# A change to a kernel

A Trainium2 kernel in Tile. Each change is traced through the code before it is run; then its result is given, and at the end why.

## The inputs

From the reference program:

~~~python
D_MODEL = 1024
BATCH = 1
SEQ = 1024
DEPTH = 2
GLA_HEADS = 4
GLA_DK = 32
GLA_DV = 64
GLA_RANK = 16
GLA_GATE_TEMP = 16.0
DIFF_HEADS = 4
DIFF_HD = 64
DIFF_DV = 2 * DIFF_HD
HGRN_HEADS = 4
HGRN_DK = 64
HGRN_DV = 64
CHUNK = 16
Q_BLOCK = 128
ROPE_THETA = 10000.0
EPS = 1e-6
F_FLOOR = 1e-30
GLA_W = GLA_HEADS * GLA_DV
DIFF_W = DIFF_HEADS * DIFF_DV
HGRN_W = HGRN_HEADS * HGRN_DV
MIX_W = GLA_W + DIFF_W + HGRN_W
IN_SIZES = (
    GLA_HEADS * GLA_DK, GLA_HEADS * GLA_DK, GLA_W, GLA_W, GLA_RANK, GLA_RANK,
    DIFF_HEADS * 2 * DIFF_HD, DIFF_HEADS * 2 * DIFF_HD, DIFF_W, DIFF_W,
    HGRN_HEADS * HGRN_DK, HGRN_HEADS * HGRN_DK, HGRN_HEADS * HGRN_DK, HGRN_W, HGRN_W,
)
IN_W = sum(IN_SIZES)
DEPTH_2 = 1
GRID_W = 64
CTX_LEN = 256
NA_HEADS = 8
NA_HEAD_DIM = 64
NA_WIDTH = NA_HEADS * NA_HEAD_DIM
NA_KH = 8
NA_KW = 16
DN_HEADS = 8
DN_DK = 64
DN_DV = 64
DN_QK_W = DN_HEADS * DN_DK
DN_WIDTH = DN_HEADS * DN_DV
DN_CONV_W = 2 * DN_QK_W + DN_WIDTH
DN_CHUNK = 64
def setup_inputs(seed=0):
    out = dict(first_inputs(seed))
    for name, value in second_inputs(seed + 1).items():
        if name != "x":
            out[name + "_2"] = value
    return out
def setup_inputs(seed=0):
    import zlib
    import numpy as np
    out = dict(_drawn_inputs(seed))
    spreads = {}
    factors = {'gla_ba_fwd': 2.727,
     'gla_ba_bwd': 2.929,
     'ctx_2': 8.0,
     'c_ctx_2': 4.718,
     'mod_b_2': 8.0,
     'norm_w_2': 8.0,
     'na_q_norm_2': 8.0,
     'na_k_norm_2': 8.0,
     'na_rpb_2': 8.0,
     'dn_A_log_2': 5.317,
     'dn_norm_w_2': 8.0,
     'w_o_na_2': 3.209}
    for name, (base, spread) in spreads.items():
        noise = np.random.default_rng([zlib.crc32(name.encode()), seed]).standard_normal(out[name].shape)
        drawn = base * np.exp(spread * noise) if base else spread * noise
        out[name] = jnp.asarray(drawn.astype(out[name].dtype))
    for name, factor in factors.items():
        out[name] = (out[name] * factor).astype(out[name].dtype)
    return out
~~~

## The kernel

This version passes the check below. Parts that the changes do not touch are left out, as marked.

~~~python
import math
from contextlib import ExitStack
import numpy as np
import concourse.bass as bass
import concourse.tile as tile
from concourse import mybir
F32 = mybir.dt.float32
F32R = mybir.dt.float32r
U8 = mybir.dt.uint8
AF = mybir.ActivationFunctionType
ALU = mybir.AluOpType
AX = mybir.AxisListType
PSUM = bass.MemoryType.PSUM
DRAM = bass.MemoryType.DRAM
P = 128
T = 1024
D = 1024
KT = D // P
NT = T // P
EPS = 1e-6
DEPTH = 2
def constants():
# ... lines 23 to 27 left out
    for h in (2, 4, 8, 16):
        m.append(((s // (2 * h)) == (t // (2 * h))) & ((s // h) != (t // h)))
# ... lines 30 to 43 left out
    same = (j // 64) == (i // 64)
# ... lines 45 to 53 left out
    c["r2row"] = np.stack([cos[:16], sin[:16]], 0).reshape(-1).copy()
    c["r2col"] = np.stack([np.concatenate([cos, cos], 0), np.concatenate([sin, sin], 0)], 1).copy()
# ... lines 56 to 58 left out
def host_layout(inp):
# ... lines 60 to 63 left out
    for cb, kbs in ((0, (0, 1)), (3, (2, 3, 4)), (7, (6, 7))):
        qr, qc = q[:, None] // 8, q[:, None] % 8 + cb * 8
        kk = np.arange(P * len(kbs))[None, :]
        kr, kc = (kk % P) // 8, kk % 8 + kbs[0] * 8 + (kk // P) * 8
        r0 = np.clip(qr - 4, 0, 8)
        c0 = np.clip(qc - 8, 0, 48)
        ok = (kr >= r0) & (kr < r0 + 8) & (kc >= c0) & (kc < c0 + 16)
        idx = np.where(ok, np.clip(kr - qr + 7, 0, 14) * 31 + np.clip(kc - qc + 15, 0, 30), 15 * 31)
        out.append(flat[:, idx])
# ... lines 73 to 79 left out
    def __init__(self, pool, bufs, default=1, others={}):
        self.pool, self.bufs, self.default, self.others = pool, bufs, default, others
    def tile(self, shape, dt, tag, name, bufs=None):
        if tag in self.others:
            pool, tag = self.others[tag]
            return pool.tile(shape, dt, tag, name)
        return self.pool.tile(shape, dt, tag=tag, name=name, bufs=bufs or self.bufs.get(tag, self.default))
class Filler:
    def __init__(self, tc, low=0):
        self.tc, self.low = tc, low
        self.q, self.done, self.credit = [], {}, 0.0
    def add(self, name, gen):
        self.q.append((name, gen))
    def first(self, name, gen):
        self.q.insert(0, (name, gen))
    def step(self):
        name, gen = self.q[0]
        try:
            return next(gen)
# ... lines 99 to 102 left out
    def us(self, t, k=None):
        self.credit += t
        self.tc.cur_priority += self.low
        if k is not None:
# ... lines 107 to 109 left out
        self.tc.cur_priority -= self.low
        if k is not None:
            k.after = None
    def need(self, name):
        while name not in self.done:
            assert self.q, name
            self.step()
        return self.done[name]
# ... lines 118 to 120 left out
def split(k, raw, H, L, leng=None):
    nc = k.nc
    nc.scalar.copy(H, raw)
    (leng or nc.vector).tensor_tensor(L, raw, H.bitcast(F32), ALU.subtract)
class Weights:
    def __init__(self, k, src, n, slots=None, leng=None):
        nc = k.nc
        self.n = n
        per = min(KT, 512 // n)
        self.per = per if slots is None else 2 * per
        self.H, self.L = [], []
        for i in range(0, KT, per):
            raw = k.wp.tile([P, per, n], F32, tag="wr", name="wr")
            nc.sync.dma_start(raw, src[i * P:(i + per) * P, :].rearrange("(k p) n -> p k n", p=P))
            o = i % self.per
            if o == 0:
                for x, tag in ((self.H, "wH"), (self.L, "wL")):
                    if slots is None:
                        x.append(k.wp.tile([P, per, n], F32R, tag=tag, name=tag))
                    else:
                        x.append(k.dn.tile([P, 2 * per, n], F32R, tag=next(slots), name=tag))
            H, L = self.H[-1][:, o:o + per], self.L[-1][:, o:o + per]
            split(k, raw, H, L, leng)
    def part(self, kt):
        i, j = divmod(kt, self.per)
        return self.H[i][:, j, :], self.L[i][:, j, :]
def held(k, inst):
    if k.after is not None:
        info = mybir.DependencyInfo(mybir.DependencyClass.NoSync, mybir.DependencyReason.DATA)
        k.tc.add_manual_dep(inst.ins, k.after.ins.name, info, reason="filler keeps its place")
class Burst:
    AHEAD = 100000
    def __init__(self, k):
        self.k, self.first = k, None
    def __enter__(self):
        return self
    def __call__(self, inst):
        if self.first is None:
            self.first = inst
            self.k.tc.cur_priority -= self.AHEAD
        else:
            info = mybir.DependencyInfo(mybir.DependencyClass.NoSync, mybir.DependencyReason.DATA)
            self.k.tc.add_manual_dep(inst.ins, self.first.ins.name, info, reason="a burst stays in one piece")
        self.k.mark = inst
    def __exit__(self, *_):
        if self.first is not None:
            self.k.tc.cur_priority += self.AHEAD
CHUNK = 4
def accumulate(k, ps, terms):
    cost = 0.0
    for i, (x, y) in enumerate(terms):
# ... lines 172 to 178 left out
def now(gen):
    while True:
        try:
            next(gen)
        except StopIteration as e:
            return e.value
def proj_cm(k, W, c0, m, half):
    ps = k.pj.tile([P, 512], F32, tag="pj", name="pj")
    terms = []
    for kt in range(KT):
        wh, wl = W.part(kt)
        hh, hl = k.hH[half][:, kt, :], k.hL[half][:, kt, :]
        terms += [(x[:, c0:c0 + m], y) for x, y in ((wh, hh), (wh, hl), (wl, hh))]
    yield from accumulate(k, ps[:m, :], terms)
    return ps
def proj_tm(k, W, tt):
    ps = k.pj.tile([P, 512], F32, tag="pj", name="pj")
    half, o = divmod(tt, 4)
    terms = []
    for kt in range(KT):
        wh, wl = W.part(kt)
        hh = k.hH[half][:, kt, o * P:(o + 1) * P]
        hl = k.hL[half][:, kt, o * P:(o + 1) * P]
        terms += [(hh, wh), (hh, wl), (hl, wh)]
    yield from accumulate(k, ps[:, :W.n], terms)
    return ps
def rstd_of(k, ssq, n, scale, pool, tag):
    nc = k.nc
    r = pool.tile([P, n], F32, tag=tag, name=tag)
    nc.gpsimd.tensor_scalar(r, ssq, scale, EPS, ALU.mult, ALU.add)
    nc.gpsimd.tensor_tensor(r, r, k.mhalf[:, :n], ALU.pow)
    return r
def transpose_split(k, src, half, o):
    nc = k.nc
    for g in range(2):
        ps = k.sm.tile([P, 512], F32, tag="sm", name="tps")
        for j in range(4):
            c = g * 4 + j
            nc.tensor.transpose(ps[:, j * P:(j + 1) * P], src[:, c * P:(c + 1) * P], k.ident)
        pv = ps.rearrange("p (j t) -> p j t", j=4)
        H = k.hH[half][:, g * 4:g * 4 + 4, o * P:(o + 1) * P]
# ... lines 220 to 236 stand in the diff
    return t
def col(k, src, pool, tag):
    t = pool.tile([P, 1], F32, tag=tag, name=tag)
    k.nc.sync.dma_start(t, src.rearrange("(p o) -> p o", o=1))
    return t
def gate_tm(k, W, tt):
    nc = k.nc
    ps = yield from proj_tm(k, W, tt)
    th = k.st.tile([P, 256], F32, tag="th", name="th", bufs=1)
    nc.scalar.activation(th, ps[:, :256], AF.Tanh, scale=0.5)
    sg = k.wk.tile([P, 256], F32, tag="sg", name="sg")
    nc.vector.scalar_tensor_tensor(sg, th, 1.0, ps[:, :256], ALU.add, ALU.mult)
    return sg
def scan_levels(k, nh, q, kf, kb, A, S):
    nc = k.nc
    dk = P // nh
    B = k.wk.tile([P, T], F32, tag="be", name="B")
    E = k.wk.tile([P, T], F32, tag="be", name="E")
# ... lines 255 to 266 left out
    at = [[k.wk.tile([P, 2, 4, P], F32, tag="at", name="at") for _ in range(nh // 2)] for _ in range(2)]
    for half in range(2):
# ... lines 269 to 276 left out
        banks = [k.big.tile([P, 2, 4, P], F32, tag="big", name="psb") for _ in range(nh // 2)]
        with Burst(k) as burst:
            for c in range(4):
                for r, kk in ((1, K1), (0, K0)):
                    for h in reversed(range(nh)):
# ... lines 282 to 285 left out
                        burst(nc.tensor.matmul(pv[:, r, :], kk[rows, c * P:(c + 1) * P], qv[:, r, :], start=True, stop=True))
        for i, ps in enumerate(banks):
            nc.scalar.copy(at[half][i].rearrange("p h c (i r) -> p (h c) r i", r=2),
# ... lines 289 to 291 left out
    for li, h in enumerate((2, 4, 8, 16, 32, 64)):
        for half in range(2):
# ... lines 294 to 302 left out
            banks = [k.big.tile([P, 2, 4, P], F32, tag="big", name="psl") for _ in range(nh // 2)]
# ... lines 304 to 309 left out
            for i, ps in enumerate(banks):
                dst = at[half][i].rearrange("p h c t -> p (h c) t")
                src = ps.rearrange("p h c t -> p (h c) t")
                if h >= 32:
                    for o in range(0, P, h):
                        x = o ^ h
                        nc.scalar.copy(dst[o:o + h, :, x:x + h], src[o:o + h, :, x:x + h])
# ... lines 317 to 320 left out
    return dict(nh=nh, q=q, kf=kf, kb=kb, A=A, S=S, B=B, E=E, at=at)
def scan_finish(k, c, v, vc0, y_out):
    nc = k.nc
    nh, q, kf, kb, A, S, B, E, at = (c[x] for x in ("nh", "q", "kf", "kb", "A", "S", "B", "E", "at"))
# ... lines 325 to 332 left out
    U = k.wk.tile([P, 2, 8, 64], F32, tag="U", name="U")
    for half in range(2):
        for d, src in ((0, B), (1, E)):
# ... lines 336 to 340 left out
            nc.scalar.copy(kT, ps)
# ... lines 342 to 348 left out
            nc.scalar.copy(U[:, d, half * 4:half * 4 + 4, :], pu)
# ... lines 350 to 356 left out
    for c in range(8):
        po = k.sm.tile([P, 512], F32, tag="sm", name="po")
        first = True
        for d, qh, i in ((0, A, c - 1), (1, S, c + 1)):
# ... lines 361 to 365 left out
            nc.tensor.matmul(po[:, :w], qh[:, c * P:(c + 1) * P], bd, start=first, stop=False)
            first = False
        for h in range(nh):
            k.mark = nc.tensor.matmul(po[:, h * 64:(h + 1) * 64], at[c // 4][h // 2][:, h % 2, c % 4, :],
# ... lines 370 to 372 left out
def head_norm_gate(k, po, w, sg, tt, y0):
    nc = k.nc
    nh = w // 64
    sq = k.st.tile([P, 256], F32, tag="sq", name="sq", bufs=1)
    nc.scalar.activation(sq[:, :w], po[:, :w], AF.Square)
    ss = k.st.tile([P, 4], F32, tag="ss4", name="ss4")
    nc.vector.tensor_reduce(ss[:, :nh], sq[:, :w].rearrange("p (h e) -> p h e", h=nh), axis=AX.X, op=ALU.add)
    r = rstd_of(k, ss[:, :nh], nh, 1.0 / 64, k.st, "rs4")
    y = k.wk.tile([P, 256], F32, tag="y", name="y")
    nc.vector.tensor_tensor(y[:, :w], po[:, :w], sg, ALU.mult)
    yv = y[:, :w].rearrange("p (h e) -> p h e", h=nh)
    nc.vector.tensor_tensor(yv, yv, r.unsqueeze(2).to_broadcast([P, nh, 64]), ALU.mult)
    nc.sync.dma_start(k.ydram[tt][:, y0:y0 + w], y[:, :w])
RATE = {"pre": 25.6, "gla": 4.95, "fin": 1.09, "hgrn": 2.53, "diff": (2.53, 1.36, 0.8), "low": 300}
EARLY = 100
def layer(k, l, xin, xout):
    nc = k.nc
    a = k.a
# ... lines 391 to 410 stand in the diff
        out = []
        for i, f in enumerate(fs):
            t = k.wk.tile([P, T], F32, tag="in", name="cmt")
# ... lines 414 to 419 stand in the diff
        per = 1 if tag == "v" else 4
        v = []
        for tt in range(NT):
            if tt % per == 0:
                t = k.wk.tile([P, per, 256], F32, tag=tag, name="v")
            ps = yield from proj_tm(k, W, tt)
            nc.scalar.copy(t[:, tt % per, :], ps[:, :256])
            v.append(t[:, tt % per, :])
        return v
    def gates(c0):
        W = Weights(k, w_in[:, c0:c0 + 256], 256)
        g = []
        for tt in range(NT):
            g.append((yield from gate_tm(k, W, tt)))
        return g
    def gla_gates():
        wa = k.wk.tile([32, 2, P], F32, tag="wa", name="wa")
        nc.gpsimd.memset(wa, 0.0)
        nc.sync.dma_start(wa[0:16, 0, :], a["gla_wa2_fwd"][l])
        nc.sync.dma_start(wa[16:32, 1, :], a["gla_wa2_bwd"][l])
# ... lines 440 to 447 stand in the diff
            f = k.wk.tile([P, T], F32, tag="in", name="f")
            e = k.wk.tile([P, T], F32, tag="be", name="fe")
            for half in range(2):
                hs = slice(half * 512, half * 512 + 512)
                ps = k.sm.tile([P, 512], F32, tag="sm", name="z")
                nc.tensor.matmul(ps, wa[:, d, :], aT[:, hs], start=True, stop=True)
                nc.scalar.activation(e[:, hs], ps, AF.Abs, bias=ba)
                nc.vector.tensor_scalar(f[:, hs], ps, ba, 0.0, ALU.add, ALU.min)
            fs.append((f, e))
        for f, e in fs:
            nc.scalar.activation(e, e, AF.Exp, scale=-1.0)
        for f, e in fs:
            nc.scalar.activation(e, e, AF.Ln, bias=1.0)
        for f, e in fs:
            nc.vector.tensor_tensor(f, f, e, ALU.subtract)
            nc.scalar.activation(f, f, AF.Exp, scale=1.0 / 16)
        return [f for f, e in fs]
    def hgrn_gate(t, base):
        c1, nc1, c0 = k.lbc[:, l, 0, t:t + 1], k.lbc[:, l, 1, t:t + 1], k.lbc[:, l, 2, t:t + 1]
        W = Weights(k, w_in[:, base + t * P:base + t * P + P], P)
        f = k.wk.tile([P, T], F32, tag="in", name="f")
        kx = k.wk.tile([P, T], F32, tag="in", name="kx")
        for half in range(2):
            hs = slice(half * 512, half * 512 + 512)
            ps = yield from proj_cm(k, W, 0, P, half)
            nc.scalar.activation(f[:, hs], ps, AF.Tanh, scale=0.5)
        nc.vector.tensor_scalar(kx, f, nc1, c1, ALU.mult, ALU.add)
        nc.vector.tensor_scalar(f, f, c1, c0, ALU.mult, ALU.add)
# ... lines 476 to 483 stand in the diff
        F.add(f"hq{t}", cm_tile(2848 + t * P, P, [copy]))
    for t in range(2):
        F.add(f"hf{t}", hgrn_gate(t, 3104))
        F.add(f"hb{t}", hgrn_gate(t, 3360))
        if t == 0:
            F.add("hv", values(3616))
            F.add("hg", gates(3872))
    for pair in range(2):
        F.add(f"d{2 * pair}", diff_prep(k, 2 * pair, w_in))
        F.add(f"dv{pair}", values(1824 + pair * 256, ("at", "v")[pair]))
        F.add(f"dg{pair}", gates(2336 + pair * 256))
        F.add(f"d{2 * pair + 1}", diff_prep(k, 2 * pair + 1, w_in))
    def run(gen, us):
        while True:
            try:
                next(gen)
            except StopIteration as e:
                return e.value
            F.us(us, k)
    def beside(gen, other):
        for i, x in enumerate(gen):
# ... lines 505 to 512 stand in the diff
        nc.sync.dma_start(k.rsin, a["rsin"])
    k.nwc = norm_columns(k, l)
    F.us(RATE["pre"])
    sc = run(scan_levels(k, 4, q, kk, kk, fs[0], fs[1]), RATE["gla"])
    v, sg = F.need("gv"), F.need("gg")
    run(scan_finish(k, sc, v, 0, lambda c, po: head_norm_gate(k, po, 256, sg[c], c, 0)), RATE["fin"])
    for t in range(2):
        o = t * P
        q = F.need(f"hq{t}")[0]
        ff, kf = F.need(f"hf{t}")
        fb, kb = F.need(f"hb{t}")
        sc = run(scan_levels(k, 2, q, kf, kb, ff, fb), RATE["hgrn"])
        v, sg = F.need("hv"), F.need("hg")
        run(scan_finish(k, sc, v, o, lambda c, po: head_norm_gate(k, po, P, sg[c][:, o:o + P], c, 768 + o)), RATE["fin"])
    mods = (x for i in range(3) for x in mod_chunk(k, l * 3 + i))
    for hd in range(4):
        stk = F.need(f"d{hd}")
        v, sg = F.need(f"dv{hd // 2}"), F.need(f"dg{hd // 2}")
        att = diff_attend(k, l, hd, stk, v, (hd % 2) * P, sg)
        if hd < 3:
            run(beside(att, mods), RATE["diff"][hd])
            continue
        for _ in mods:
            pass
        if l == DEPTH - 1:
            for _ in context_norm(k):
                pass
        F.drain()
        out = output(k, l, xin, xout)
        next(out)
        for i, _ in enumerate(att):
            if i > 2 and i % 3 == 2:
                next(out)
        early = context(k) if l == DEPTH - 1 else iter(())
        for _ in out:
            pass
        k.tc.cur_priority -= EARLY
        for _ in early:
            pass
        k.tc.cur_priority += EARLY
def output(k, l, xin, xout):
    nc = k.nc
    a = k.a
    wH = [k.hp.tile([P, KT, 512], F32R, tag="hH", name="woH") for _ in range(2)]
    wL = [k.hp.tile([P, KT, 512], F32R, tag="hL", name="woL") for _ in range(2)]
    w = a["w_out"][l].rearrange("(k p) n -> p k n", p=P)
    for hf in range(2):
        for kt in range(0, KT, 2):
            src = k.wk.tile([P, 2, 512], F32, tag="at", name="wor")
            nc.sync.dma_start(src, w[:, kt:kt + 2, hf * 512:hf * 512 + 512])
            for i in range(2):
                H, w_ = wH[hf][:, kt + i, :], k.nwc[kt + i]
                nc.scalar.activation(H, src[:, i, :], AF.Copy, scale=w_)
                nc.vector.scalar_tensor_tensor(wL[hf][:, kt + i, :], src[:, i, :], w_, H.bitcast(F32), ALU.mult, ALU.subtract)
    row = row_bcast(k, a["norm_post"][l], D, k.wk, "U" if l == DEPTH - 1 else "in")
    nxt = row_bcast(k, a["norm_pre"][l + 1], D, k.wk, "U") if l < DEPTH - 1 else None
    k.xh = [k.dp.tile([P, D], F32, tag=f"xh{l}_{t}", name=f"xh{l}_{t}") for t in range(NT)]
    yield
    for tt in range(NT):
        y = k.wk.tile([P, D], F32, tag="at", name="yt")
        nc.sync.dma_start(y, k.ydram[tt])
        x = k.wk.tile([P, D], F32, tag="at", name="xr")
        nc.sync.dma_start(x, xin(tt))
        yH = k.wk.tile([P, KT, P], F32R, tag="in", name="yH")
        yL = k.wk.tile([P, KT, P], F32R, tag="in", name="yL")
        for g in range(2):
# ... lines 579 to 583 left out
            nc.scalar.copy(yH[:, g * 4:g * 4 + 4, :], pv)
            nc.vector.tensor_tensor(yL[:, g * 4:g * 4 + 4, :], pv, yH[:, g * 4:g * 4 + 4, :].bitcast(F32), ALU.subtract)
        o = k.wk.tile([P, D], F32, tag="in", name="o")
        ss = k.st.tile([P, 2], F32, tag="ss2", name="ss2")
        for hf in range(2):
            hs = slice(hf * 512, hf * 512 + 512)
            ps = k.pj.tile([P, 512], F32, tag="pj", name="pout")
# ... lines 591 to 595 left out
            jk = k.wk.tile([P, 512], F32, tag="pr", name="jk")
            nc.scalar.copy(o[:, hs], ps)
            nc.scalar.activation(jk, ps, AF.Square, accum_out=ss[:, hf:hf + 1])
        s1 = k.st.tile([P, 1], F32, tag="ss", name="ss")
        nc.vector.tensor_tensor(s1, ss[:, 0:1], ss[:, 1:2], ALU.add)
        r = rstd_of(k, s1, 1, 1.0 / D, k.st, "rs")
        nc.vector.scalar_tensor_tensor(o, o, r, row, ALU.mult, ALU.mult)
        nc.vector.tensor_tensor(o, o, x, ALU.add)
        nc.sync.dma_start(xout(tt), o)
        hs = [slice(i * 512, i * 512 + 512) for i in range(2)]
        xh = [k.wk.tile([P, 512], F32, tag="tmp", name="xh") for _ in range(2)]
        s2 = k.st.tile([P, 2], F32, tag="ss2", name="ss2")
        for i in range(2):
            nc.scalar.activation(xh[i], o[:, hs[i]], AF.Square, accum_out=s2[:, i:i + 1])
        s1 = k.st.tile([P, 1], F32, tag="ss", name="ss")
        nc.vector.tensor_tensor(s1, s2[:, 0:1], s2[:, 1:2], ALU.add)
        r = rstd_of(k, s1, 1, 1.0 / D, k.st, "rs")
        for i in range(2):
            if nxt is None:
                nc.vector.tensor_scalar_mul(xh[i], o[:, hs[i]], r)
            else:
                nc.vector.scalar_tensor_tensor(xh[i], o[:, hs[i]], r, nxt[:, hs[i]], ALU.mult, ALU.mult)
            nc.sync.dma_start(k.xh[tt][:, hs[i]], xh[i])
        yield
def diff_prep(k, hd, w_in):
    nc = k.nc
    Wq = Weights(k, w_in[:, 800 + hd * P:928 + hd * P], P)
    Wk = Weights(k, w_in[:, 1312 + hd * P:1440 + hd * P], P)
    stk = {}
    for nm, W in (("q", Wq), ("k", Wk)):
        s0 = k.wk.tile([P, T], F32R, tag="in", name=nm + "0")
        s1 = k.wk.tile([P, T], F32R, tag="in", name=nm + "1")
        for half in range(2):
            hs = slice(half * 512, half * 512 + 512)
            ps = yield from proj_cm(k, W, 0, P, half)
            raw = k.wk.tile([P, 512], F32, tag="pr", name="raw")
            xs = k.wk.tile([P, 512], F32, tag="pr", name="xs")
            nc.scalar.activation(raw, ps, AF.Copy, scale=0.125 if nm == "q" else 1.0)
# ... lines 634 to 639 left out
            nc.scalar.copy(s0[0:64, hs], raw[0:64, :])
            nc.scalar.copy(s1[64:128, hs], raw[64:128, :])
# ... lines 642 to 645 left out
    for c in range(2):
# ... lines 647 to 649 left out
        sw.append(s)
    return stk["q"], stk["k"], sw
def diff_attend(k, l, hd, stks, v, vc0, sg):
    nc = k.nc
    sq_, sk, sw = stks
    for qt in range(NT):
        qs = slice(qt * P, qt * P + P)
        ps_, Z = [], []
        for c in range(2):
# ... lines 659 to 667 left out
            nc.scalar.activation(p, ps, AF.Exp, bias=nm, accum_out=z)
            ps_.append(p)
            Z.append(z)
# ... lines 671 to 679 left out
        wT = k.wk.tile([P, KT, P], F32, tag="at", name="wT")
        for g in range(2):
# ... lines 682 to 685 left out
            nc.scalar.copy(wT[:, g * 4:g * 4 + 4, :], pt.rearrange("p (j t) -> p j t", j=4))
# ... lines 687 to 691 left out
        ss = k.st.tile([P, 1], F32, tag="ss", name="ss")
        nc.scalar.activation(sq[:, :P], po[:, :P], AF.Square, scale=rz[:, 0:1], accum_out=ss)
        r = rstd_of(k, ss, 1, 1.0 / P, k.st, "rs")
# ... lines 695 to 702 left out
    cp = k.cp
    a = k.a
    k.lvlmask = cp.tile([P, 4, P], U8, tag="lvlmask", name="lvlmask")
    lm = k.wk.tile([P, 4, P], F32, tag="be", name="lm")
# ... lines 707 to 752 left out
    t = k.cp.tile([P, 3], F32, tag="nwc", name="nwc")
# ... lines 754 to 760 left out
def program(tc, a, out):
    nc = tc.nc
    k = K(tc, a)
    with ExitStack() as ctx:
        gp = ctx.enter_context(tc.tile_pool(name="gp", bufs=1))
        dp = ctx.enter_context(tc.tile_pool(name="dp", bufs=1, space=DRAM))
# ... lines 767 to 773 left out
        k.gate_d = dp.tile([1, D], F32, tag="gate_d", name="gate_d")
        last = dp.tile([T, D], F32, tag="xlast", name="xlast")
        k.xfull = last
        xs = [[last[t * P:(t + 1) * P, :] if l == DEPTH - 1 else dp.tile([P, D], F32, tag=f"x{l}_{t}", name=f"x{l}_{t}") for t in range(NT)] for l in range(DEPTH)]
        x0 = a["x"][0]
        xin = lambda tt: x0[tt * P:(tt + 1) * P, :]
        k.wp = TagPool(ctx.enter_context(tc.tile_pool(name="wp", bufs=1)), {"wr": 2, "wH": 4, "wL": 4})
        k.st = TagPool(ctx.enter_context(tc.tile_pool(name="st", bufs=1)), {"th": 2, "sq": 2}, 4)
        k.pj = TagPool(ctx.enter_context(tc.tile_pool(name="pj", bufs=1, space=PSUM)), {"pj": 2})
        k.sm = TagPool(ctx.enter_context(tc.tile_pool(name="sm", bufs=1, space=PSUM)), {"sm": 2})
        k.shared = TagPool(ctx.enter_context(tc.tile_pool(name="wk", bufs=1)), {"in": 10, "be": 3})
        k.dn = TagPool(None, {"kt": 3, "kT": 2, "v": 2, "sys": 2, "rr": 2, "vd": 2, "vn": 2},
                       others=dict({t: (k.shared, "in") for t in ("qd", "A", "M", "Tm")}, cv=(k.shared, "be")))
        with ExitStack() as c2:
            k.hp = c2.enter_context(tc.tile_pool(name="hp", bufs=2))
            k.wk = TagPool(c2.enter_context(tc.tile_pool(name="wl", bufs=1)),
                           {"tmp": 4, "at": 4, "pr": 2, "v": 9, "sg": 8, "y": 2, "bd": 2, "wa": 1},
                           others={t: (k.shared, t) for t in ("in", "be")})
            k.big = TagPool(c2.enter_context(tc.tile_pool(name="big", bufs=2, space=PSUM)), {"big": 2})
            cp = k.cp = c2.enter_context(tc.tile_pool(name="cp", bufs=1))
            for l in range(DEPTH):
                k.ydram = [dp.tile([P, D], F32, tag=f"y{l}_{t}", name=f"y{l}_{t}") for t in range(NT)]
                x_l = xs[l]
                xout = lambda tt, x_l=x_l: x_l[tt]
                layer(k, l, xin, xout)
                xin = xout
        k.wk = None
        second_block(k, ctx, out)
def mod_prepare(k, cp):
# ... lines 803 to 807 left out
    nc.scalar.activation(th, k.sc, AF.Tanh, scale=0.5)
# ... lines 809 to 814 left out
def mod_chunk(k, j):
    nc = k.nc
    n = 256 if j < 4 else 512
    for c0 in range(j * 512, j * 512 + 512, n):
        acc = k.wk.tile([P, 512], F32, tag="tmp", name="acc")
        for k0 in range(0, KT, 512 // n):
            raw = k.wk.tile([P, 512 // n, n], F32, tag="tmp", name="modw")
            nc.sync.dma_start(raw, k.a["mod_w_2"][0, k0 * P:(k0 + 512 // n) * P, c0:c0 + n].rearrange("(k p) n -> p k n", p=P))
            for m in range(512 // n):
                kt = k0 + m
                for i in range(512 // n):
# ... lines 826 to 828 left out
                    else:
                        nc.scalar.activation(u, raw[:, m], AF.Copy, scale=k.sc[:, i, kt:kt + 1])
            if k0 % 4 == 4 - 512 // n:
                yield 0
        ps = k.sm.tile([P, 512], F32, tag="sm", name="pmod")
        if j < 4:
            for b in range(4):
                nc.tensor.matmul(ps[:, b * 2:b * 2 + 2], acc[:, b * P:(b + 1) * P], k.ones[:, 0:2], start=True, stop=True)
            t0 = c0 // P
            nc.vector.tensor_tensor(k.modx[:, :, t0:t0 + 2], ps[:, :8].rearrange("p (i b r) -> p i b r", i=2, r=2)[:, :, :, 0],
                                    k.modb[:, t0:t0 + 2].unsqueeze(1).to_broadcast([P, 2, 2]), ALU.add)
        else:
            nc.tensor.matmul(ps, k.ones, acc, start=True, stop=True)
            g = k.wk.tile([P, 512], F32, tag="tmp", name="grow")
            nc.scalar.copy(g, ps)
            nc.sync.dma_start(k.gate_d[:, (j - 4) * 512:(j - 4) * 512 + 512], g[0:1, :])
NX, NC = 16, 4
# ... lines 846 to 854 left out
def proj2_cm(k, W, c0, m, t0, n):
    ps = k.pj.tile([P, 512], F32, tag="pj", name="pj")
    terms = []
    for kt in range(KT):
        wh, wl = W.part(kt)
        hh, hl = h_cm(k, kt, t0, n)
        terms += [(x[:, c0:c0 + m], y) for x, y in ((wh, hh), (wh, hl), (wl, hh))]
    yield from accumulate(k, ps[:m, :n], terms)
    return ps
def proj2_tm(k, W, cb):
    ps = k.pj.tile([P, 512], F32, tag="pj", name="pj")
    terms = []
    for kt in range(KT):
        wh, wl = W.part(kt)
# ... lines 869 to 873 left out
    yield from accumulate(k, ps[:, :W.n], terms)
# ... lines 875 to 877 left out
def modulated(k, i, xs, parts):
    nc = k.nc
    n = len(xs) * P
    for kt in range(KT):
        ps = k.sm.tile([P, 512], F32, tag="sm", name="tps")
        for j, x in enumerate(xs):
# ... lines 884 to 892 left out
def context_norm(k):
    nc = k.nc
    k.xc = [k.dp.tile([P, D], F32, tag=f"xc{t}", name=f"xc{t}") for t in range(2)]
    for t in range(2):
        hs = [slice(i * 512, i * 512 + 512) for i in range(2)]
        xh = [k.wk.tile([P, 512], F32, tag="tmp", name="xc") for _ in range(2)]
        ss = k.st.tile([P, 2], F32, tag="ss2", name="ss2")
        for i in range(2):
            nc.sync.dma_start(xh[i], k.a["ctx_2"][0, t * P:(t + 1) * P, hs[i]])
            junk = k.wk.tile([P, 512], F32, tag="tmp", name="junk")
            nc.scalar.activation(junk, xh[i], AF.Square, accum_out=ss[:, i:i + 1])
        s1 = k.st.tile([P, 1], F32, tag="ss", name="ss")
        nc.vector.tensor_tensor(s1, ss[:, 0:1], ss[:, 1:2], ALU.add)
        r = rstd_of(k, s1, 1, 1.0 / D, k.st, "rs")
        for i in range(2):
            nc.gpsimd.tensor_scalar_mul(xh[i], xh[i], r)
            nc.sync.dma_start(k.xc[t][:, hs[i]], xh[i])
        yield
def context(k):
# ... lines 912 to 919 left out
    for tt in range(2):
        x = [k.wk.tile([P, 256], F32, tag="v", name="hx") for _ in range(4)]
        for i in range(4):
            nc.sync.dma_start(x[i], k.xc[tt][:, i * 256:(i + 1) * 256])
        xs.append(lambda kt, x=x: x[kt // 2][:, kt % 2 * P:kt % 2 * P + P])
# ... lines 925 to 930 left out
def hidden(k):
    for g, tags in enumerate((("kT", "kT", "kt", "kt"), ("v", "v", "Tm", "Tm"))):
        xs = []
        for j, tag in enumerate(tags):
            x = k.dn.tile([P, D], F32, tag=tag, name="hx")
            k.nc.sync.dma_start(x, k.xh[g * 4 + j])
            xs.append(lambda kt, x=x: x[:, kt * P:(kt + 1) * P])
        modulated(k, 0, xs, lambda kt: [x[:, kt, 0:T].rearrange("p (b g e) -> p b g e", b=8, g=2)[:, :, g, :] for x in (k.H, k.L)])
def head_t(k, dst, src, scale=None):
    nc = k.nc
    for g in range(2):
        ps = k.sm.tile([P, 4, P], F32, tag="sm", name="ht")
        for j in range(4):
            nc.tensor.transpose(ps[:, j, :], src[:, (g * 4 + j) * P:(g * 4 + j + 1) * P], k.ident)
        for a in range(2):
            for b in range(2):
                d = dst[a * 64:a * 64 + 64, g * 8 + b:g * 8 + 8:2, :]
                s = ps[b * 64:b * 64 + 64, :, a * 64:a * 64 + 64]
                if scale is not None:
                    nc.scalar.activation(d, s, AF.Copy, scale=scale)
                else:
                    nc.scalar.copy(d, s)
def conv_raw(k, i, p):
    nc = k.nc
    ch0 = O_DNQ + i * 512 + p * P
    W = Weights(k, k.a["w_in_2"][0][:, ch0:ch0 + P], P)
    t = k.fl.tile([P, T], F32, tag="cvs", name="cvs")
    for half in range(2):
        ps = yield from proj2_cm(k, W, 0, P, half * 512, 512)
        nc.scalar.copy(grid(t, half), ps.rearrange("p (b r c) -> p b r c", b=4, r=16))
    nc.sync.dma_start(k.cv_d[i][p], t)
def conv_ctx(k, i):
    nc = k.nc
    raw = k.dn.tile([P, T], F32, tag="cv", name="cvc")
    for q in range(4):
        ch0 = O_DNQ + i * 512 + q * P
        W = Weights(k, k.a["w_in_2"][0][:, ch0:ch0 + P], P)
        nc.scalar.copy(raw[:, q * TC:(q + 1) * TC], now(proj2_cm(k, W, 0, P, CTX, TC))[:, :TC])
    return raw
def conv_silu(k, i, p, raw=None):
# ... lines 971 to 979 left out
    for t0, m, t in segs:
        w = [k.convw[:, t, j:j + 1] for j in range(3)]
        s, f, b = slice(t0, t0 + m), slice(t0 + 1, t0 + m), slice(t0, t0 + m - 1)
        nc.scalar.activation(acc[:, s], raw[:, s], AF.Copy, scale=w[1])
# ... lines 984 to 986 left out
    nc.scalar.activation(raw, acc, AF.Tanh, scale=0.5)
# ... lines 988 to 990 left out
def rstd16(k, src, scale, post):
    nc = k.nc
    sq = k.dn.tile([P, T], F32, tag="cv", name="sq16")
    nc.scalar.activation(sq, src.rearrange("p n e -> p (n e)"), AF.Square)
    r = k.st.tile([P, NX], F32, tag="G", name="l2r")
    nc.vector.tensor_reduce(r, sq.rearrange("p (n e) -> p n e", e=64), axis=AX.X, op=ALU.add)
    nc.gpsimd.tensor_scalar(r, r, scale, EPS, ALU.mult, ALU.add)
# ... lines 998 to 1001 left out
def l2_rope(k, t, scale, rope):
    nc = k.nc
    sq, r = rstd16(k, t, 0.25, 0.5 * scale)
# ... lines 1005 to 1022 left out
def delta_scalars(k):
    nc = k.nc
    a = k.a
    W = Weights(k, a["w_in_2"][0][:, O_DNB:O_DNB + 32], 32)
    rows = k.dn.tile([32, T], F32, tag="v", name="barows")
    rowc = k.dn.tile([32, TC], F32, tag="systmp", name="barowc")
    nc.scalar.copy(rowc, now(proj2_cm(k, W, 0, 32, CTX, TC))[:32, :TC])
    for half in range(2):
        ps = now(proj2_cm(k, W, 0, 32, half * 512, 512))
        nc.scalar.copy(grid(rows, half), ps[:32].rearrange("p (b r c) -> p b r c", b=4, r=16))
# ... lines 1033 to 1036 left out
    for i in range(2):
        bt = k.dn.tile([NCH, 16, 64], F32, tag="sys", name="bt")
        nc.sync.dma_start(bt, bad[16 * i:16 * i + 16].rearrange("r (n j) -> n r j", j=64))
        bts.append(bt)
    w = 8 * NCH
    def columns(i):
        ps = k.sm.tile([P, 512], F32, tag="sm", name="bcol")
# ... lines 1044 to 1047 left out
        t = k.st.tile([P, 8], F32, tag="ba", name="dnb")
# ... lines 1049 to 1055 left out
    nc.scalar.activation(beta.rearrange("p q n -> p (q n)"), columns(0), AF.Tanh, scale=0.5)
# ... lines 1057 to 1064 left out
    nc.scalar.activation(e, e, AF.Exp, scale=-1.0)
# ... lines 1066 to 1068 left out
    ps = k.sm.tile([P, 512], F32, tag="sm", name="pgc")
    g4 = z.rearrange("p (d q) n -> p d (q n)", d=2)
    tri = k.dn.tile([P, 3, P], F32, tag="kT", name="tri")
    for i, nm in enumerate(("triF", "triB", "onesblk")):
# ... lines 1073 to 1087 left out
    for i, src in enumerate((k.gc, beta)):
# ... lines 1089 to 1091 left out
    nc.scalar.copy(gr.rearrange("p i d e -> p (i d e)"), pt[:4 * NCH, :])
# ... lines 1093 to 1113 left out
def solve(k, p, M, Tm):
# ... lines 1115 to 1125 left out
    A = k.dn.tile([P, 32, 32], F32, tag="sys", name="sysA")
# ... lines 1127 to 1165 left out
    for d in range(2):
        ps = k.sm.tile([P, n, 32], F32, tag="sm", name="pY")
# ... lines 1168 to 1175 left out
        for lo, hi in lohi:
            s = hi if d == 0 else lo
            nc.scalar.activation(Y[s], ps[s], AF.Copy, scale=-1.0)
# ... lines 1179 to 1187 left out
        for lo, hi in lohi:
            if d == 0:
                nc.scalar.copy(Tm[0][lo, :, 32:64], pz[lo])
            else:
                nc.scalar.copy(Tm[1][hi, :, 0:32], pz[hi])
# ... lines 1193 to 1196 left out
def delta_prep(k, p, raw=(None, None, None)):
    nc = k.nc
    D_ = Delta()
    D_.p = p
    acc = yield from conv_silu(k, 1, p, raw[1])
# ... lines 1202 to 1204 left out
    yield from l2_rope(k, D_.kt, 1.0, p != CTX)
# ... lines 1206 to 1209 left out
    for d in range(2):
        D_.M.append(k.dn.tile([P, NX, 64], F32, tag="M", name="M"))
        gate_rows(k, D_.M[d], d, p)
        decay(k, D_.M[d], d, p)
        D_.Tm.append(k.dn.tile([P, NX, 64], F32, tag="Tm", name="Tm"))
        yield
    for c0 in (0, 8):
        ps = k.sm.tile([P, 8, 64], F32, tag="sm", name="pkk")
        with Burst(k) as burst:
            for c in range(8):
                for r in HEADS:
                    burst(nc.tensor.matmul(ps[r, c, :], D_.kT[r, c0 + c, :], D_.kT[r, c0 + c, :], start=True, stop=True))
        for d in range(2):
            nc.vector.tensor_tensor(D_.M[d][:, c0:c0 + 8, :], ps, D_.M[d][:, c0:c0 + 8, :], ALU.mult)
        yield
    return D_
def delta_rest(k, D_, raw=(None, None, None)):
    p = D_.p
    sol = solve(k, p, D_.M, D_.Tm)
    next(sol)
    acc = yield from conv_silu(k, 2, p, raw[2])
# ... lines 1231 to 1233 left out
    if p != CTX:
        acc = yield from conv_silu(k, 0, p)
        q = k.dn.tile([P, NX, 64], F32, tag="cv", name="q")
        head_t(k, q, acc)
        next(sol)
        yield
        for _ in l2_rope(k, q, 0.125, True):
            next(sol)
# ... lines 1242 to 1244 left out
        next(sol)
        yield
    yield from sol
def delta_read(k, D_):
    nc = k.nc
    D_.qd, D_.A = [], []
    for d in range(2):
# ... lines 1252 to 1255 left out
        D_.qd.append(e)
        D_.A.append(k.dn.tile([P, NX, 64], F32, tag="A", name="A"))
        gate_rows(k, D_.A[d], d, D_.p)
        decay(k, D_.A[d], d, D_.p)
    for c0 in (0, 8):
        ps = k.sm.tile([P, 8, 64], F32, tag="sm", name="pqk")
        with Burst(k) as burst:
            for c in range(8):
                for r in HEADS:
                    burst(nc.tensor.matmul(ps[r, c, :], D_.kT[r, c0 + c, :], D_.qT[r, c0 + c, :], start=True, stop=True))
        for d in range(2):
            nc.vector.tensor_tensor(D_.A[d][:, c0:c0 + 8, :], ps, D_.A[d][:, c0:c0 + 8, :], ALU.mult)
        yield
def chain_step(k, D_, todo, S, o=None):
    nc = k.nc
    def products(rows):
        out = [k.cx.tile([P, 512], F32, tag="cx", name=nm) for nm, *_ in rows]
        with Burst(k) as burst:
            for x, (_, lhsT, n, rhs) in reversed(list(zip(out, rows))):
# ... lines 1275 to 1279 left out
    for x, (d, n, q, i) in zip(px, todo):
        rr = k.dn.tile([P, 64], F32, tag="rr", name="rr")
        nc.vector.scalar_tensor_tensor(rr, x[:, 0:64], k.negd[:, q[0], q[1]:q[1] + 1], D_.v[:, n, :], ALU.mult, ALU.add)
        rrs.append(rr)
    yield
    pvs = products([("pv", D_.Tm[d], n, rr) for rr, (d, n, q, i) in zip(rrs, todo)])
    for x, (d, n, q, i) in zip(pvs, todo):
        vd = k.dn.tile([P, 64], F32, tag="vd", name="vd")
        nc.vector.tensor_scalar_mul(vd, x[:, 0:64], k.gl[:, q[0], q[1]:q[1] + 1])
        vds.append(vd)
        if o is not None:
            vn = k.dn.tile([P, 64], F32, tag="vn", name="vn")
            nc.scalar.copy(vn, x[:, 0:64])
            vns.append(vn)
# ... lines 1294 to 1296 left out
    for x, (d, n, q, i) in zip(pss, todo):
        s = S[i] if o is None else k.dn.tile([P, 64], F32, tag=f"S{d}", name="S", bufs=2)
# ... lines 1299 to 1301 left out
    if o is not None:
        pos = [k.co.tile([P, 512], F32, tag="co", name="po") for _ in todo]
# ... lines 1304 to 1309 left out
        for po, (d, n, q, i) in zip(pos, todo):
            if (d == 0) == (n < 8):
                nc.scalar.copy(o[:, n, :], po[:, 0:64])
# ... lines 1313 to 1315 left out
def ctx_chain(k, D_):
    S = {}
# ... lines 1318 to 1320 left out
    for j in range(NC):
        for p in range(4):
            yield from chain_step(k, D_, [(d, p * NC + jj, (d * 4 + p, NX + jj), d * 4 + p) for d, jj in ((0, j), (1, NC - 1 - j))], S)
    k.S = S
def x_chain(k, D_):
    p = D_.p
    D_.o = k.dn.tile([P, NX, 64], F32, tag="o", name="o")
    for j in range(NX):
        yield from chain_step(k, D_, [(d, n, (d * 4 + p, n), d * 4 + p) for d, n in ((0, j), (1, NX - 1 - j))], k.S, D_.o)
# ... lines 1330 to 1344 left out
def z_silu(k, W, c0, half, th=None):
    nc = k.nc
    ps = yield from proj2_cm(k, W, c0, P, half * 512, 512)
    if th is None:
        th = k.fl.tile([P, 512], F32, tag="fl", name="zth")
    nc.scalar.activation(th, ps, AF.Tanh, scale=0.5)
    nc.vector.scalar_tensor_tensor(th, th, 1.0, ps, ALU.add, ALU.mult)
    return th
def delta_gate(k, p):
    W = Weights(k, k.a["w_in_2"][0][:, O_DNZ + p * P:O_DNZ + p * P + P], P)
    for half in range(2):
        z = yield from z_silu(k, W, 0, half)
        k.nc.sync.dma_start(k.zd[p][:, half * 512:half * 512 + 512], z)
def merge_gate(k, base, ct, gd):
    nc = k.nc
    W = Weights(k, k.a["w_in_2"][0][:, base + ct * P:base + ct * P + P], P)
    for half in range(2):
        ps = yield from proj2_cm(k, W, 0, P, half * 512, 512)
        th = k.fl.tile([P, 512], F32, tag="fl", name="gth")
        nc.scalar.activation(th, ps, AF.Tanh, scale=0.5)
# ... lines 1365 to 1367 left out
def na_normed(k, off, g, scale, n, dst):
    nc = k.nc
    W = Weights(k, k.a["w_in_2"][0][:, off + g * 256:off + g * 256 + 256], 256)
    def flush(tl, c0):
        ps = k.co.tile([P, 2, 2, P], F32, tag="co", name="qkt")
# ... lines 1373 to 1387 left out
    for c0 in range(0, n, 2):
        tl = []
        for cb in (c0, c0 + 1):
# ... lines 1391 to 1395 left out
            ss = k.st.tile([P, 4], F32, tag="ss4", name="ss4")
# ... lines 1397 to 1406 left out
def na_values(k, g):
    nc = k.nc
    W = Weights(k, k.a["w_in_2"][0][:, O_NAV + g * 256:O_NAV + g * 256 + 256], 256)
    for cb in range(10):
        t = k.fl.tile([P, 256], F32, tag="qn", name="nv")
        ps = yield from proj2_tm(k, W, cb)
# ... lines 1413 to 1423 left out
    def slot(name, dt=F32R):
# ... lines 1425 to 1439 left out
def na_attend(k, h, stacks, oz, win, con):
# ... lines 1441 to 1443 left out
    for cb in range(8):
# ... lines 1445 to 1459 left out
        nc.vector.tensor_tensor_reduce(out=s[:, :nw], in0=pw[:, :nw], in1=bias[:, bo:bo + nw], op0=ALU.add, op1=ALU.max,
                                       scale=1.0, scalar=-3e38, accum_out=mx[:, 0:1])
# ... lines 1462 to 1485 left out
def na_gate(k, pr):
    W = Weights(k, k.a["w_in_2"][0][:, O_NAZ + pr * P:O_NAZ + pr * P + P], P)
    z = k.dn.tile([P, T], F32, tag=("qT", "o")[pr % 2], name="naz")
    for half in range(2):
# ... lines 1490 to 1493 left out
def oz_parts(k, i, c, slots, t=None):
# ... lines 1495 to 1505 left out
        raw = k.wp.tile([P, 2, 256], F32, tag="wr", name="wr")
        nc.sync.dma_start(raw, k.a[("w_o_na_2", "w_o_dn_2")[i]][0][r * 256:r * 256 + 256, ct2 * 256:ct2 * 256 + 256].rearrange("(k p) n -> p k n", p=P))
        H = k.wp.tile([P, 2, 256], F32R, tag="wH", name="wH")
        L = k.wp.tile([P, 2, 256], F32R, tag="wL", name="wL")
        nc.scalar.activation(H, raw, AF.Copy, scale=k.wsc[:, i:i + 1])
# ... lines 1511 to 1515 left out
    ps = k.pj.tile([P, 512], F32, tag="pj", name="pu")
    terms = []
    for c in range(4):
        wh, wl = (x[c // 2][:, c % 2, j * P:(j + 1) * P] for x in W)
# ... lines 1520 to 1524 left out
def merge_delta(k, ct2, parts):
    nc = k.nc
    W = out_weights(k, 1, ct2)
    for j in range(2):
        ct = ct2 * 2 + j
        for half, hs in enumerate(HALVES):
# ... lines 1531 to 1535 left out
def merge(k, na, out):
# ... lines 1537 to 1540 left out
    for ct2 in range(4):
        W = out_weights(k, 0, ct2)
# ... lines 1543 to 1560 left out
    for c in range(4):
        cs = slice(c * 256, c * 256 + 256)
        slots = iter(("kt", "kT", "v", "Tm") if c % 2 else ("M", "qd", "Tm", "sys")) if c else None
        W = Weights(k, a["w_out_2"][0][:, cs], 256, slots, nc.vector)
        for tt in range(NT):
            x = k.fl.tile([P, 256], F32, tag="qn", name="xf")
            nc.sync.dma_start(x, blk(k.xfull, tt)[:, :, cs])
            ps = k.pj.tile([P, 512], F32, tag="pj", name="pf")
# ... lines 1569 to 1580 left out
def delta_phase(k):
    F = Filler(k.tc, F_SHARE["low"])
# ... lines 1583 to 1588 left out
    for name, gen in (x for part in order for x in part):
        F.add(name, gen)
    def prep(p):
        for i in (1, 2, 0):
            F.need(f"c{i}{p}")
        D_ = yield from delta_prep(k, p)
# ... lines 1595 to 1598 left out
        for _ in main:
# ... lines 1600 to 1616 left out
    def ctx():
        D_ = yield from delta_prep(k, CTX, k.raws)
# ... lines 1619 to 1644 left out
        for _ in delta_finish(k, cur):
# ... lines 1646 to 1657 left out
        for i, _ in enumerate(na_attend(k, h, cur, oz, (k.cx, "cx"), (k.co, "co"))):
# ... lines 1659 to 1736 left out
~~~

## The check

Each version is built for the chip and then run in the instruction-level simulator with its race detector on. The run must end, and the outputs must be finite and agree with the reference within bounds. A version can fail by a data race, a semaphore race, a deadlock, NaN or inf, wrong values, a read of memory that it has not written, or a refusal by the build. The simulator fills memory that was never written with NaN and refuses most reads of bytes that still belong to an earlier tile. Tile gives a tile its slot at its first write; tiles of one tag take their slots in the order in which the code first writes them, while other ready work may be reordered; a deadlock over slots is found when the kernel is built.

## Change 1, to the kernel above

~~~diff
--- before.py
+++ after.py
@@ -220,17 +220,13 @@
         L = k.hL[half][:, g * 4:g * 4 + 4, o * P:(o + 1) * P]
         nc.scalar.copy(H, pv)
         nc.vector.tensor_tensor(L, pv, H.bitcast(F32), ALU.subtract)
-def prenorm(k, x, row=None):
-    nc = k.nc
-    h = k.wk.tile([P, D], F32, tag="in", name="hn")
+def prenorm(k, x, row):
+    nc = k.nc
+    jk = k.wk.tile([P, D], F32, tag="at", name="jn")
     ss = k.st.tile([P, 1], F32, tag="ss", name="ss")
-    nc.scalar.activation(h, x, AF.Square, accum_out=ss)
+    nc.scalar.activation(jk, x, AF.Square, accum_out=ss)
     r = rstd_of(k, ss, 1, 1.0 / D, k.st, "rs")
-    if row is None:
-        nc.vector.tensor_scalar_mul(h, x, r)
-    else:
-        nc.vector.scalar_tensor_tensor(h, x, r, row, ALU.mult, ALU.mult)
-    return h
+    nc.vector.scalar_tensor_tensor(x, x, r, row, ALU.mult, ALU.mult)
 def row_bcast(k, src, n, pool, tag):
     t = pool.tile([P, n], F32, tag=tag, name=tag)
     k.nc.sync.dma_start(t, src.partition_broadcast(P))
@@ -391,20 +387,13 @@
     w_in = a["w_in"][l]
     hn = []
     for tt in range(NT):
-        if l == 0:
-            x = k.wk.tile([P, D], F32, tag="at", name="x")
-            nc.sync.dma_start(x, xin(tt))
-            if tt == 0:
-                row = row_bcast(k, a["norm_pre"][l], D, k.wk, "in")
-            hn.append(prenorm(k, x, row))
-        else:
-            h = k.wk.tile([P, D], F32, tag="in", name="hn")
-            nc.sync.dma_start(h, k.xh[tt])
-            hn.append(h)
+        h = k.wk.tile([P, D], F32, tag="in", name="hn")
+        nc.sync.dma_start(h, xin(tt) if l == 0 else k.xh[tt])
+        if l == 0 and tt == 0:
+            row = row_bcast(k, a["norm_pre"][l], D, k.wk, "in")
+        hn.append(h)
     k.hH = [k.hp.tile([P, KT, 512], F32R, tag="hH", name="hH") for _ in range(2)]
     k.hL = [k.hp.tile([P, KT, 512], F32R, tag="hL", name="hL") for _ in range(2)]
-    for tt in range(NT):
-        transpose_split(k, hn[tt], tt // 4, tt % 4)
     F = Filler(k.tc, RATE["low"])
     def cm_tile(c0, n, fs):
         W = Weights(k, w_in[:, c0:c0 + n], n)
@@ -414,6 +403,14 @@
             for half in range(2):
                 f(t[:, half * 512:half * 512 + 512], (yield from proj_cm(k, W, i * P, P, half)))
             out.append(t)
+        return out
+    def cm_halves(c0, n, fs):
+        W = Weights(k, w_in[:, c0:c0 + n], n)
+        out = [k.wk.tile([P, T], F32, tag="in", name="cmt") for _ in fs]
+        for half in range(2):
+            for i, f in enumerate(fs):
+                f(out[i][:, half * 512:half * 512 + 512], now(proj_cm(k, W, i * P, P, half)))
+            yield
         return out
     def values(c0, tag="v"):
         W = Weights(k, w_in[:, c0:c0 + 256], 256)
@@ -440,8 +437,8 @@
         Wa = Weights(k, w_in[:, 768:800], 32)
         aT = k.wk.tile([32, T], F32, tag="be", name="aT")
         for half in range(2):
-            ps = yield from proj_cm(k, Wa, 0, 32, half)
-            nc.scalar.copy(aT[:, half * 512:half * 512 + 512], ps[:32, :])
+            nc.scalar.copy(aT[:, half * 512:half * 512 + 512], now(proj_cm(k, Wa, 0, 32, half))[:32, :])
+            yield
         fs = []
         for d, nm in ((0, "gla_ba_fwd"), (1, "gla_ba_bwd")):
             ba = col(k, a[nm][l], k.st, "ba")
@@ -476,8 +473,6 @@
         nc.vector.tensor_scalar_max(f, f, 1e-30)
         return f, kx
     copy = lambda d, s_: nc.scalar.copy(d, s_)
-    F.add("gf", gla_gates())
-    F.add("gqk", cm_tile(0, 256, [lambda d, s_: nc.scalar.activation(d, s_, AF.Copy, scale=32 ** -0.5), copy]))
     F.add("gv", values(256))
     F.add("gg", gates(512))
     for t in range(2):
@@ -505,8 +500,17 @@
             if i % 3 == 2:
                 next(other, None)
             yield x
-    q, kk = F.need("gqk")
-    fs = F.need("gf")
+    first = (gla_gates(), cm_halves(0, 256, [lambda d, s_: nc.scalar.activation(d, s_, AF.Copy, scale=32 ** -0.5), copy]))
+    for half in range(2):
+        for tt in range(half * 4, half * 4 + 4):
+            if l == 0:
+                prenorm(k, hn[tt], row)
+            transpose_split(k, hn[tt], half, tt % 4)
+        k.tc.cur_priority += RATE["low"]
+        for gen in first:
+            next(gen)
+        k.tc.cur_priority -= RATE["low"]
+    fs, (q, kk) = (now(gen) for gen in first)
     if l == 0:
         layer_constants(k)
         nc.sync.dma_start(k.rcos, a["rcos"])
~~~

### Trace

1. Hunks in order.
   - `prenorm(k, x, row)`: normalises in place. The Square junk goes to `jk` (tag "at", 4 slots); the result overwrites `x`.
   - Layer head: eight `h` tiles (tag "in", 10 slots) are loaded by DMA, plus `row` (tag "in") in layer 0. The eager prenorm and transpose loop is removed.
   - `cm_halves`: new generator holding one 256-column `Weights`, two "in" tiles, and "pj" PSUM tiles (2 slots). It yields after each half.
   - `gla_gates`: each half now runs `now(proj_cm(...))`, copies to `aT` (tag "be", 3 slots), and yields.
   - The `gf` and `gqk` entries leave the filler.
   - Main body: a loop over two halves prenorms and transposes four tiles, then advances both generators once. Afterwards `now` finishes them.

2. `prenorm`. `nc.scalar.activation(jk, x, AF.Square, accum_out=ss)` reads all 1024 columns of `x`. Then `nc.vector.scalar_tensor_tensor(x, x, r, row, ALU.mult, ALU.mult)` writes `x`. Does the overwrite disturb the Square? It needs `r`, which derives from `ss`, and Tile tracks the WAR on `x`. Is in-place operation a half-split hazard? Input and output coincide exactly, element for element, and there are two SBUF tensor inputs, for which the Trainium skill on VectorE gives no 2-port mode. Each element is read before its own result is written. Operands are fp32 SBUF at partition 0, with a `[P,1]` scalar `r`. This closes.

3. `jk` uses "at", 4 KiB per partition, the same size as the old `x` tile that used that tag. No growth. Each `jk` has one writer and no later reader, so its slot frees directly.

4. "in" slots, layer 0. First writes run h0, row, h1 ... h7, which is 9 of 10. `cm_halves` then writes `out[0]` (tenth slot) and `out[1]`. Does `out[1]` wait for something later? h0 to h3 have their last reads in `transpose_split` for half 0, traced before the generators advance, so a slot comes free. Later, `f` for d = 0 and 1 need two more: h1 to h3, and `row` after `prenorm(hn[7])`, are free. In layer 1 there is no row and the eight loads read `k.xh[tt]`, so pressure is lower. This closes on tag "in".

5. Reads of `hH[half]`. In trip half = 0, `transpose_split(k, hn[tt], half, tt % 4)` fills columns 0 to 511 over tt 0 to 3, before `proj_cm(..., 0)`. In trip half = 1, tt 4 to 7 fill `hH[1]` and `hL[1]`. Every read of a half follows its four writers. This closes.

6. Generator control. `first` holds two generators. Trip 0: each runs to its first yield. Trip 1: each runs to its second yield. `now(gen)` then runs `gla_gates` through the gate computation to `return`, and `cm_halves` directly to `return out`. Unpacking as `fs, (q, kk)` matches the order. Nothing printed still asks `F.need` for "gf" or "gqk". This closes.

7. Weight slots. The pool is declared `{"wr": 2, "wH": 4, "wL": 4}`. Per `Weights`, `per = min(KT, 512 // n)`, and with `slots is None`, `self.per = per`, so `o = i % self.per` is 0 on each trip and each trip takes a fresh "wH" and "wL".
   - `Wa`, n = 32: per = min(8, 16) = 8. One trip, so 1 "wH" and 1 "wL".
   - `cm_halves` W, n = 256: per = min(8, 2) = 2. Trips i = 0, 2, 4, 6, so 4 "wH" and 4 "wL".
   Live together: 5 of each, against 4 slots. Previously "gf" stood first in the filler and ran to completion before `cm_tile` built its weights, so the 1 and the 4 did not have to coexist. Now do they?

8. Trace of trip half = 0. `next(gla_gates)` builds `Wa` (wH number 1), runs `proj_cm(k, Wa, 0, 32, 0)`, copies to `aT[:, 0:512]` and yields. `Wa` still has a reader to come: `proj_cm(k, Wa, 0, 32, 1)` on trip half = 1. `next(cm_halves)` then builds W: wH numbers 2, 3, 4 take the remaining slots. Number 5 (i = 6, serving kt 6 and 7) is first written by `nc.scalar.copy(H, raw)` and needs a released slot.

9. Which earlier tile can release for number 5?
   - Numbers 2 to 4 belong to the same W. They are read by `cm_halves` for half 0 and again for half 1, and each of those accumulations also runs over kt 6 and 7.
   - Number 1 is `Wa`. A release depends on all accessors of the tile, including the gla half 1 matmuls.
   Could the scheduler bring those gla half 1 matmuls forward, since they do not read W?

10. PSUM blocks that. "pj" has 2 slots, and tiles of a tag are first written in code order:
   - pj1: gla half 0, released after its copy to `aT`.
   - pj2: `cm_halves` half 0, i = 0.
   - pj3: `cm_halves` half 0, i = 1.
   - pj4: gla half 1.
   pj4 may be first written only after pj2 and pj3 were, and it needs one of their slots. pj2 is released only after its evacuating activation, which needs the whole accumulation over kt 0 to 7. kt 6 and 7 come from `W.part(6)` and `W.part(7)`, divmod by per = 2, index 3, which is wH number 5. pj3 has the same need.

11. The cycle: wH number 5 waits for `Wa` to be released; `Wa` waits for gla half 1 matmuls; those need pj4; pj4 waits for pj2 or pj3 to be evacuated; both wait for matmuls that read wH number 5. "wL" repeats it, since `(wh, hl), (wl, hh)` also use the L tile of index 3.
   Can releasing wH numbers 2 to 4 early break it? Their half 1 reads write pj5 and pj6, later in the same tag than pj4, so no. The `cur_priority` changes alter order among ready work only, and none of these nodes becomes ready. The left-out interior of `accumulate` is handed the full `terms` list, so it cannot drop kt 6 and 7 from a correct sum.

12. Remaining places. "be": `aT`, then two `e` tiles, 3 of 3; `layer_constants` takes `lm` after these finish. "wa" has one slot and one tile per layer. "wr": raw tiles release after their split; the fifth would stall only behind the same wH number 5. Nothing here is met earlier.

13. Weighing. The in-place norm, the "in" slots and the half ordering close. The weight slots do not: five tiles must coexist in four slots, and two PSUM slots prevent the reordering that would free one. This holds for layer 0 on every schedule, so the forecast is a slot deadlock found when the kernel is built.

Verdict before the run: it deadlocks (chance of passing: 4 in 100).

### Result

The version deadlocked.

~~~text
DeadlockException: Deadlock detected!
Tile wa_8586 (needed by I-8587, InstMemset from kernel.py::434) is waiting for a slot of tag 'wa' (without tag= or offset=, a tile's tag is its name) of pool 'wl' (bufs=1); all of that tag's slots are held by wa_216.
Tile nwc_8867 (needed by I-8868, InstDMACopy from kernel.py::760) is waiting for a slot of tag 'nwc' (without tag= or offset=, a tile's tag is its name) of pool 'cp' (bufs=1); all of that tag's slots are held by nwc_594.
Tile dnb_17498 (needed by I-17499, InstDMACopy from kernel.py::1055) is waiting for a slot of tag 'ba' of pool 'st' (bufs=4); all of that tag's slots are held by ba_493, ba_505, ba_8835, ba_8847.
Tile wr_608 (needed by I-609, InstDMACopy from kernel.py::134) is waiting for a slot of tag 'wr' (without tag= or offset=, a tile's tag is its name) of pool 'wp' (bufs=2); all of that tag's slots are held by wr_271, wr_602.
Tile wH_273 (needed by I-275, InstTensorCopy from kernel.py::123) is waiting for a slot of tag 'wH' (without tag= or offset=, a tile's tag is its name) of pool 'wp' (bufs=4); all of that tag's slots are held by wH_222, wH_255, wH_261, wH_267.
Tile pj_415 (needed by I-416, InstMatmult from kernel.py::172) is waiting for a slot of tag 'pj' (without tag= or offset=, a tile's tag is its name) of pool 'pj' (bufs=2); all of that tag's slots are held by pj_279, pj_305.
If the tiles on a line above must be live at the same time, raise bufs= for their tag or give some of them another tag.
  line 1737, in kernel: with tile.TileContext(nc, schedule_with_timeline_sim=True) as tc:
~~~

## Trying a fix

Step 11 found this fault: wH_273 is number 5 of step 8, wH_222 is Wa, and pj_415 is the pj4 of step 10, blocked by pj_279 and pj_305. Placing Wa's H and L in the shared "in" slots leaves four wH and four wL for cm_halves.

~~~diff
--- before.py
+++ after.py
@@ -435,5 +435,5 @@
         nc.sync.dma_start(wa[0:16, 0, :], a["gla_wa2_fwd"][l])
         nc.sync.dma_start(wa[16:32, 1, :], a["gla_wa2_bwd"][l])
-        Wa = Weights(k, w_in[:, 768:800], 32)
+        Wa = Weights(k, w_in[:, 768:800], 32, iter(("M", "M")))
         aT = k.wk.tile([32, T], F32, tag="be", name="aT")
         for half in range(2):
~~~

Tag "M" maps to the shared "in" slots, and each new tile takes 2 KiB of a 4 KiB slot, so no space is added. In layer 0 Wa's H takes the tenth slot; its L and the two outputs follow h0 to h2, already transposed. Both pj tiles of half 0 can then finish. The remaining risk is a hidden wait on "in" or another fault that the deadlock concealed. Chance of passing: 87 in 100.

The patched version passed the check.

The run confirms that moving both `Wa` tiles to the "in" slots lets the build finish, with outputs within bounds in the simulator; the patched version was not run on a chip. It cures the fault and keeps the interleaving whole. It gives up two of ten "in" slots until gla half 1 is done, and in layer 0 `Wa`'s L tile waits for h0's release. Raising "wH" and "wL" to 5, untried, would add 4 KiB per partition, more than the SBUF pools open during the layers leave.

## Why change 1 failed

The deciding rule is that a tile waits until one of its tag's slots is released, as the message shows, and a slot is released only after the last access to the tile that holds it. Before the change "gf" stood before "gqk" in the filler, so `Wa` was read for both halves before the wider set was built.

On a chip. The build stops while the instructions are being ordered, so no program exists and nothing reaches a chip.

The trace in hindsight. Steps 7 to 11 decided it, and their counts and the order of the "pj" tiles agree with the message. One clause of step 11 is wrong, without effect on the verdict: `(wh, hl)` takes `hl` from `k.hL`, so only `(wl, hh)` reads the weight set's L tile of index 3. Step 11 rested on the left-out interior of `accumulate`, taking it to run all `terms`; the message agrees with that. The result settles whether a reordering could free `Wa`: it could not. The failing build does not settle steps 2 to 5. The patched version keeps the lines of all of them and passed as a whole, but step 4's count of "in" tiles grows there by the two of `Wa`.

To carry over. When generators that each hold a weight set are interleaved instead of run to the end, add up their tiles per tag against `bufs`, and check whether the few PSUM slots let the older set's last reads go before the newer set's last tile is written.
